# A change to a kernel

A Trainium2 kernel in raw Bass. Each change is traced through the code before it is run; then its result is given, and at the end why.

## The inputs

From the reference program:

~~~python
D_MODEL = 1024
BATCH = 1
SEQ = 1024
DEPTH = 1
DEC_BATCH = 8
DEC_SEQ = 1
PAST_LEN = 8192
PAGE_SIZE = 128
EPS = 1e-6
Q_BLOCK = 128
MLA_HEADS = 8
MLA_NOPE = 64
MLA_ROPE = 32
MLA_V = 64
Q_LORA = 256
KV_LORA = 128
ROPE_BASE = 10000.0
MLA_SCALE = (MLA_NOPE + MLA_ROPE) ** -0.5
DSA_HEADS = 8
DSA_HEAD_DIM = 64
DSA_SCALE = DSA_HEAD_DIM ** -0.5
IDX_HEADS = 8
IDX_DIM = 64
IDX_TOPK_MAX = 256
REL_BUCKETS = 32
REL_MAX_DIST = 128
N_EXPERTS = 64
TOP_K = 6
N_GROUPS = 8
TOPK_GROUPS = 4
D_EXPERT = 256
D_SHARED = 256
ROUTED_SCALE = 2.5
EXPERT_BLOCK = 128
MLA_OUT = MLA_HEADS * MLA_V
DSA_OUT = DSA_HEADS * DSA_HEAD_DIM
MIX_WIDTH = MLA_OUT + DSA_OUT
IN_SIZES = (Q_LORA, KV_LORA, MLA_ROPE, DSA_OUT, DSA_OUT, DSA_OUT, IDX_HEADS * IDX_DIM, IDX_DIM, IDX_HEADS)
D_IN = Q_LORA + KV_LORA + MLA_ROPE + 3 * DSA_OUT + IDX_HEADS * IDX_DIM + IDX_DIM + IDX_HEADS
kernel_name = 'hymba_mla_dsa_moe_adaln_step'
~~~

## The kernel

This version passes the check below. Parts that the changes do not touch are left out, as marked.

~~~python
import math
from contextlib import ExitStack
import numpy as np
import concourse.bass as bass
from concourse import mybir
F32 = mybir.dt.float32
I32 = mybir.dt.int32
U32 = mybir.dt.uint32
BF16 = mybir.dt.bfloat16
ALU = mybir.AluOpType
ACT = mybir.ActivationFunctionType
AX = mybir.AxisListType
RMAX = bass.bass_isa.ReduceOp.max
P = 128
D = 1024
KD = D // P
SEQ, NS, PAST, PAGE = 1024, 8, 8192, 128
NT = SEQ // P
NTOK = SEQ + NS
# ... lines 20 to 28 left out
NE, TK, NG, TKG, DE = 64, 6, 8, 4, 256
# ... lines 30 to 35 left out
NBLK = NE + (NTOK * TK - NE) // P
# ... lines 37 to 103 left out
        def sem(name):
            if name not in sem_cache:
                sem_cache[name] = nc.alloc_semaphore(name)
            return sem_cache[name]
        stage_name = [""]
        def alloc(ctx):
            def sb(name, shape, dt=F32):
                return ctx.enter_context(nc.sbuf_tensor(stage_name[0] + name, shape, dt))
# ... lines 112 to 114 left out
        sb, _ = alloc(root)
        K = sb("K", [P, CONST.shape[1]])
        G = {"K": K, "c": lambda k: K[:, CONST_AT[k][0]:CONST_AT[k][0] + CONST_AT[k][1]]}
# ... lines 118 to 122 left out
        G["expert"] = sb("expert", [2, P], I32)
        G["nblk"] = sb("nblk", [1, 1], I32)
        G["list"] = sb("list", [P, NBLK], I32)
        for st in (stage_ada, stage_in, stage_mix, stage_prompt, stage_sample, stage_out, stage_dispatch, stage_shared, stage_routed,
                   stage_combine):
# ... lines 128 to 140 left out
def stage_ada(nc, T, G, sem, sb, ps):
# ... lines 142 to 153 left out
    s_k, s_c, s_w = sem("ada_const"), sem("ada_c"), [sem(f"ada_w{i}") for i in range(3)]
# ... lines 155 to 227 left out
def stage_in(nc, T, G, sem, sb, ps):
# ... lines 229 to 234 left out
    junk, st = sb("junk", [P, D]), sb("st", [P, 4, NT + 1])
# ... lines 236 to 239 left out
    s_w, s_x, s_ss, s_rs, s_xn, s_t, s_h, s_p, s_e, s_o, s_eps, s_b = (
# ... lines 241 to 244 left out
    with nc.Block() as block:
# ... lines 246 to 254 left out
        def evac(eng, t, groups):
            R = P if t < NT else NS
            for g in groups:
# ... lines 258 to 263 left out
                else:
                    eng.tensor_copy(pr[t % 2][0:R, a:b], pp[g][0:R, 0:b - a]).then_inc(s_e, 1)
        @block.scalar
        def _(act):
            act.wait_ge(s_eps, 1)
            for t, R in tiles():
# ... lines 270 to 272 left out
                act.activation(junk[0:R, :], x[t % 2][0:R, :], ACT.Square, accum_out=st[0:R, 0, t:t + 1]).then_inc(s_ss, 1)
                act.wait_ge(s_ss, t + 1)
                act.activation(st[0:R, 1, t:t + 1], st[0:R, 0, t:t + 1], ACT.Sqrt, scale=1.0 / D, bias=epst[0:R, 0:1]).then_inc(s_rs, 1)
# ... lines 276 to 278 left out
                act.activation(xn[t % 2][0:R, :], x[t % 2][0:R, :], ACT.Copy, scale=st[0:R, 2, t:t + 1]).then_inc(s_xn, 1)
# ... lines 280 to 314 left out
        def _(dve):
            dve.memset(epst[:, :], EPS).then_inc(s_eps, 1)
            for t, R in tiles():
                dve.wait_ge(s_rs, 2 * t + 1)
                dve.reciprocal(st[0:R, 2, t:t + 1], st[0:R, 1, t:t + 1]).then_inc(s_rs, 1)
# ... lines 320 to 335 left out
def stage_mix(nc, T, G, sem, sb, ps):
# ... lines 337 to 359 left out
    s_w, s_v, s_pr, s_o, s_tr, s_qT, s_ckT, s_q, s_kv = (sem("mx_" + n) for n in
# ... lines 361 to 366 left out
    with nc.Block() as block:
        @block.sync
        def _(sp):
            sp.dma_start(Wq[:, :, :], T["w_q_up"][0].rearrange("(k p) n -> p k n", p=P)).then_inc(s_w, 16)
            sp.dma_start(Wkv[:, :, :], T["w_kv_up"][0].rearrange("p (h n) -> p h n", h=H)).then_inc(s_w, 16)
            for n, g in gains.items():
                sp.dma_start(g[:, :], T[n].to_broadcast([P, g.shape[1]])).then_inc(s_w, 16)
# ... lines 374 to 400 left out
        def _(pool):
            for t, R in tiles():
# ... lines 403 to 427 left out
                pool.sem_inc(s_rd, 1)
        @block.tensor
        def _(pe):
            pe.wait_ge(s_w, 160)
# ... lines 432 to 465 left out
        def _(dve):
            link = serial(dve, s_v)
            dve.memset(eps[:, :], EPS).then_inc(s_vm, 1)
            dve.wait_ge(s_w, 160)
            n = [0]
            def norm(dst, src, cnt, w, gain, R):
                s3 = sq[0:R, 0:cnt * w].rearrange("p (c w) -> p c w", c=cnt)
                link(dve.tensor_tensor(s3, src, src, ALU.mult))
                dve.tensor_reduce(r8[0:R, 0, 0:cnt], s3, AX.X, ALU.add).then_inc(s_root, 1)
# ... lines 475 to 489 left out
            for t, R in tiles():
# ... lines 491 to 497 left out
                dve.sem_inc(s_qT, 1)
                norm(u(ckv[0:R, :]), u(p_[0:R, C_KV:C_KV + KVL]), 1, KVL, gains["g_kv_lora"], R)
                dve.sem_inc(s_qT, 1)
# ... lines 501 to 503 left out
                dve.sem_inc(s_qT, 2)
# ... lines 505 to 521 left out
                dve.sem_inc(s_rows, 1)
                dve.sem_inc(s_rd, 1)
# ... lines 524 to 544 left out
def index_and_select(nc, T, G, sem, sb, ps, kiT, U, bias, FIRST, widths, at):
# ... lines 546 to 559 left out
    s_k, s_wi, s_q, s_s, s_r, s_a, s_v, s_b, s_bd = (sem("ix_" + n) for n in ("k", "wi", "q", "s", "relu", "acc", "v", "bias", "biasd"))
    s_bit = sem("ix_bit")
    with nc.Block() as block:
# ... lines 563 to 596 left out
        def _(act):
            n = 0
            for j in range(NSEL):
                for h in range(H):
                    w = widths[FIRST + j]
                    act.wait_ge(s_s, n + 1)
                    if n >= 2:
                        act.wait_ge(s_a, n - 1)
# ... lines 605 to 610 left out
        def _(dve):
# ... lines 612 to 617 left out
            for j in range(NSEL):
                w = widths[FIRST + j]
                u = U[:, at[FIRST + j]:at[FIRST + j] + w]
                for h in range(H):
                    dve.wait_ge(s_r, n + 1)
                    if n:
                        dve.wait_ge(s_a, n)
                    if h == 0:
                        dve.tensor_scalar(u, rl[n % 2][:, 0:w], wi[:, j, h:h + 1], None, ALU.mult).then_inc(s_a, 1)
                    else:
                        dve.scalar_tensor_tensor(out=u, in0=rl[n % 2][:, 0:w], scalar=wi[:, j, h:h + 1], in1=u,
                                                 op0=ALU.mult, op1=ALU.add).then_inc(s_a, 1)
                    n += 1
            dve.wait_ge(s_a, n)
# ... lines 632 to 648 left out
            dve.sem_inc(s_bit, 1)
# ... lines 650 to 681 left out
def attend(nc, T, G, sem, sb, ps, U, bias, FIRST, widths, at):
# ... lines 683 to 701 left out
    s_k, s_vv, s_S, s_nm, s_P, s_T, s_evd, s_eva, s_O, s_on, s_row, s_mb, s_st, s_mx = (sem("at_" + n) for n in names)
# ... lines 703 to 711 left out
    with nc.Block() as block:
# ... lines 713 to 793 left out
        def evac(eng, n, odd):
            for gi in range(gfirst[n], gfirst[n + 1]):
                if gi % 2 == odd:
                    _, b0, cnt = groups[gi]
                    eng.wait_ge(s_T, gi + 1)
                    if n >= 2:
                        eng.wait_ge(s_O, n - 1)
                    dst = PT[n % 2][:, b0:b0 + cnt, :].rearrange("p a q -> p (a q)")
                    if odd:
                        eng.activation(dst, pT[1][:, 0:cnt * P], ACT.Copy).then_inc(s_eva, 1)
                    else:
                        eng.tensor_copy(dst, pT[0][:, 0:cnt * P]).then_inc(s_evd, 1)
# ... lines 806 to 821 left out
        def _(dve):
            dve.wait_ge(s_row, 2)
            nmx = [0]
            def scale_and_max(n):
# ... lines 826 to 848 left out
                dve.tensor_reduce(mx[:, k, 2:3], mxp[:, k, 0:len(parts)], AX.X, ALU.max, negate=True).then_inc(s_nm, 1)
            def norm(n):
                i, g, h = items[n]
                dve.wait_ge(s_O, n + 1)
                dve.reciprocal(rs[:, n % 2:n % 2 + 1], mx[:, n % 2, 3:4]).then_inc(s_st, 1)
                dve.wait_ge(s_st, n + 1)
# ... lines 855 to 868 left out
    def sb(name, shape, dt=F32):
        return ctx.enter_context(nc.sbuf_tensor(name, shape, dt))
# ... lines 871 to 890 left out
def sample_index(nc, T, G, sem, sb, ps, pages, pagef, SD):
# ... lines 892 to 900 left out
    s_pg, s_q, s_w, s_pi, s_z, s_qt, s_qb, s_T, s_evd, s_eva, s_u, s_S, s_R, s_v, s_a = (
# ... lines 902 to 908 left out
    with nc.Block() as block:
        @block.sync
        def _(sp):
# ... lines 912 to 915 left out
            for b in range(NS):
                sp.dma_start(WB[64 * (b % 2):64 * (b % 2) + 64, b // 2, :],
                             T["wi"][SEQ + b:SEQ + b + 1, :].to_broadcast([64, H])).then_inc(s_w, 16)
            sp.wait_ge(s_z, 1)
# ... lines 920 to 925 left out
        def _(pool):
# ... lines 927 to 929 left out
            pool.sem_inc(s_z, 1)
            pool.wait_ge(s_pg, 16)
            for pr in range(NP2):
                if pr >= 2:
                    pool.wait_ge(s_T, 17 * (pr - 1))
                pool.indirect_dma_start(out=KI[pr % 2][:, 0:PAGE, :].rearrange("p s d -> p (s d)"), out_offset=None, in_=idx_pages,
                                        in_offset=bass.IndirectOffsetOnAxis(ap=pages[:, pr:pr + 1], axis=0)).then_inc(s_k[pr % 2], 16)
# ... lines 937 to 974 left out
        def evac(eng, u):
            if u < len(uses):
                eng.wait_ge(s_T, u + 1)
                if u >= 2:
                    eng.wait_ge(s_S, u - 1)
                r = P if uses[u][1] < 16 else 64
                w = 512 if uses[u][1] < 16 else P
                if u % 2:
                    eng.activation(KT[1][0:r, 0:w], pT[1][0:r, 0:w], ACT.Copy).then_inc(s_eva, 1)
                else:
                    eng.tensor_copy(KT[0][0:r, 0:w], pT[0][0:r, 0:w]).then_inc(s_evd, 1)
        @block.scalar
        def _(act):
            for u, (pr, k) in enumerate(uses):
                if u % 2 == 0:
                    evac(act, u + 1)
                if k % 4 == 3 or k == 16:
                    b = nb(u)
                    act.wait_ge(s_S, u + 1)
                    if b >= 2:
                        act.wait_ge(s_a, b - 1)
# ... lines 996 to 1003 left out
        def _(dve):
# ... lines 1005 to 1008 left out
            dve.wait_ge(s_w, 16 * NS)
# ... lines 1010 to 1013 left out
            dve.sem_inc(s_qb, 1)
            evac(dve, 0)
            for u, (pr, k) in enumerate(uses):
                if u % 2:
                    evac(dve, u + 1)
                if k % 4 == 3 or k == 16:
# ... lines 1020 to 1025 left out
                    dve.tensor_reduce(SD[:, pr, s0:s0 + m], r, AX.X, ALU.add).then_inc(s_a, 1)
            dve.wait_ge(s_a, 5 * NP2)
            link(dve.tensor_tensor(SD[:, :, PAGE], SD[:, :, PAGE], c("fresh_neg").to_broadcast([P, NP2]), ALU.add))
def sample_mla(nc, T, G, sem, sb, ps, pagef):
# ... lines 1030 to 1074 left out
    with nc.Block() as block:
        @block.sync
        def _(sp):
# ... lines 1078 to 1083 left out
            sp.wait_ge(s_z, 1)
# ... lines 1085 to 1096 left out
        def _(pool):
# ... lines 1098 to 1101 left out
            pool.sem_inc(s_z, 1)
            pool.wait_ge(s_idx, 1)
            for pr in range(NP2):
                if pr:
                    pool.wait_ge(s_pv, pr)
                pool.indirect_dma_start(out=KR[:, 0:PAGE, :].rearrange("p s d -> p (s d)"), out_offset=None, in_=kr_rows,
                                        in_offset=bass.IndirectOffsetOnAxis(ap=kidx[:, pr:pr + 1], axis=0)).then_inc(s_kr, 16)
                for j in range(8):
                    pool.indirect_dma_start(out=L[:, 16 * j:16 * j + 16, :].rearrange("p s d -> p (s d)"), out_offset=None, in_=lat_rows,
                                            in_offset=bass.IndirectOffsetOnAxis(ap=idx[:, pr, j:j + 1], axis=0)).then_inc(s_l[j], 16)
# ... lines 1112 to 1195 left out
        def evac(eng, u):
# ... lines 1197 to 1199 left out
            eng.wait_ge(s_T, u + 1)
            if u >= 3:
                v = u - 3
                if uses[v][2] < 0:
                    eng.wait_ge(s_rr, sum(1 for x in uses[:v + 1] if x[2] < 0))
                else:
                    eng.wait_ge(s_KN, kn0[v] + uses[v][3])
            r = ROPE if (k < 0 and ch == 8) else P
            if u % 2:
                eng.activation(LT[u % 3][0:r, 0:cnt * P], pT[1][0:r, 0:cnt * P], ACT.Copy).then_inc(s_eva, 1)
            else:
                eng.tensor_copy(LT[u % 3][0:r, 0:cnt * P], pT[0][0:r, 0:cnt * P]).then_inc(s_evd, 1)
# ... lines 1212 to 1234 left out
        def _(dve):
# ... lines 1236 to 1242 left out
            dve.sem_inc(s_idx, 1)
            link(dve.tensor_tensor(qs[:, :, 0:NOPE], qs[:, :, 0:NOPE], gkn[:, :].unsqueeze(1).to_broadcast([NS, H, NOPE]), ALU.mult))
            dve.sem_inc(s_qt, 1)
# ... lines 1246 to 1253 left out
            dve.sem_inc(s_qt, 1)
            dve.wait_ge(s_pp, 2)
            link(dve.tensor_copy(QT[:, :, :], pN[0][:, 0:64].rearrange("p (h b) -> p b h", h=H)))
            dve.sem_inc(s_qt, 1)
            evac(dve, 0)
            for u, (pr, ch, k, cnt) in enumerate(uses):
                if u % 2 == 1 and u not in last_use:
                    evac(dve, u + 1)
                if k >= 0:
                    for a in range(cnt):
                        kn = kn0[u] + a
                        dve.wait_ge(s_sq, kn + 1)
                        dve.tensor_reduce(ssq[:, 16 * ch + 4 * k + a, :], SQ[kn % 2][:, :].rearrange("p (h d) -> p h d", h=H),
                                          AX.X, ALU.add).then_inc(s_red, 1)
                if u in chunk_end:
# ... lines 1269 to 1277 left out
                    dve.sem_inc(s_nrc, 1)
                if u in last_use:
# ... lines 1280 to 1285 left out
                    dve.tensor_reduce(m8[:, :], num[:, :, :].rearrange("p s h -> p h s"), AX.X, ALU.max).then_inc(s_mx, 1)
# ... lines 1287 to 1289 left out
                    dve.sem_inc(s_am, 1)
# ... lines 1291 to 1302 left out
                    dve.sem_inc(s_mx, 1)
# ... lines 1304 to 1313 left out
def sample_select(nc, T, G, sem, sb, ps, pagef, SD, gpos, grow):
# ... lines 1315 to 1319 left out
    cnt, goal, pos, sgn, thr, need, pre = (sb("z" + n, [P, NP2]) for n in ("cnt", "goal", "pos", "sgn", "thr", "need", "pre"))
# ... lines 1321 to 1330 left out
    pC, pL, pG = ps("zC"), ps("zL"), ps("zG")
    s_v, s_c, s_p, s_bit, s_bp, s_ab, s_l, s_lc, s_o, s_i, s_t = (sem("dz_" + n) for n in ("v", "c", "p", "bit", "bp", "ab", "l", "lc", "o", "i", "t"))
    per = NP2 + 4
    with nc.Block() as block:
        @block.tensor
        def _(pe):
# ... lines 1337 to 1354 left out
            pe.transpose(pG[:, 16:32], ld[1][:, :], c("ident")[0:16, 0:16]).then_inc(s_t, 1)
# ... lines 1356 to 1364 left out
        def _(dve):
# ... lines 1366 to 1373 left out
            dve.sem_inc(s_c, 1)
# ... lines 1375 to 1382 left out
            dve.sem_inc(s_bit, 1)
# ... lines 1384 to 1403 left out
            dve.sem_inc(s_c, 1)
# ... lines 1405 to 1410 left out
            dve.sem_inc(s_c, 1)
# ... lines 1412 to 1420 left out
            dve.sem_inc(s_c, 1)
# ... lines 1422 to 1435 left out
            for pr in range(NP2):
# ... lines 1437 to 1449 left out
                dve.sem_inc(s_ab, 1)
# ... lines 1451 to 1456 left out
def sample_dsa(nc, T, G, sem, sb, ps, gpos, grow):
# ... lines 1458 to 1473 left out
    s_b, s_kk, s_vv, s_v, s_m, s_M, s_p, s_e, s_o, s_n, s_r, s_c, s_st, s_dn = (
        sem("dy_" + n) for n in ("b", "k", "vv", "v", "m", "M", "p", "e", "o", "n", "r", "c", "st", "dn"))
# ... lines 1476 to 1478 left out
    with nc.Block() as block:
        @block.sync
        def _(sp):
# ... lines 1482 to 1488 left out
            sp.dma_start(T["omix"][SEQ:NTOK, 512:1024], orow[:, :]).then_inc(s_st, 16)
            sp.wait_ge(s_st, 16)
        @block.gpsimd
        def _(pool):
            for j in range(16):
                pool.indirect_dma_start(out=KS[:, j, :], out_offset=None, in_=k_rows,
                                        in_offset=bass.IndirectOffsetOnAxis(ap=grow[:, j:j + 1], axis=0)).then_inc(s_k1[j], 16)
            for j in range(16):
                pool.indirect_dma_start(out=VS[:, j, :], out_offset=None, in_=v_rows,
                                        in_offset=bass.IndirectOffsetOnAxis(ap=grow[:, j:j + 1], axis=0)).then_inc(s_vv, 16)
# ... lines 1499 to 1505 left out
        def _(dve):
# ... lines 1507 to 1515 left out
            for h in range(H):
                link(dve.tensor_tensor(M2[:, :, :], M[:, :, :], rd[:, :, h].unsqueeze(1).to_broadcast([P, 16, n]), ALU.mult))
                link(dve.tensor_reduce(mx[:, :, h], M2[:, :, :], AX.X, ALU.add))
            link(dve.tensor_tensor(mx[:, :, :], mx[:, :, :], rel[:, 0, :].unsqueeze(1).to_broadcast([P, 16, H]), ALU.add))
            for b in range(NS):
                link(dve.tensor_tensor(prod[0][:, :], kb[:, b, :], qb[:, b, :], ALU.mult))
                link(dve.tensor_reduce(sf[:, b, :], prod[0][:, :].rearrange("p (h d) -> p h d", h=H), AX.X, ALU.add))
            for j in range(16):
                dve.wait_ge(s_k1[j], 16)
                link(dve.tensor_tensor(prod[j % 2][:, :], KS[:, j, :], qb[:, j // 2, :], ALU.mult))
                link(dve.tensor_reduce(S[:, j, :], prod[j % 2][:, :].rearrange("p (h d) -> p h d", h=H), AX.X, ALU.add))
# ... lines 1527 to 1530 left out
            dve.sem_inc(s_m, 1)
# ... lines 1532 to 1536 left out
            dve.sem_inc(s_m, 1)
# ... lines 1538 to 1540 left out
            dve.sem_inc(s_p, 1)
# ... lines 1542 to 1574 left out
def stage_out(nc, T, G, sem, sb, ps):
    c = G["c"]
    Wo = sb("Wo", [P, KD, D])
    Wr = sb("Wr", [P, KD, NE])
# ... lines 1579 to 1583 left out
    h2 = [sb(f"h2{i}", [P, D]) for i in range(2)]
    mT = [sb(f"mT{i}", [P, KD, P]) for i in range(2)]
    hT = sb("hT", [P, KD, P])
    junk, st, epst = sb("ojunk", [P, D]), sb("ost", [P, 3, NT + 1]), sb("oeps", [P, 1])
    lg = G["lg"]
    pT, pY, pR = [ps(f"oT{i}") for i in range(4)], [ps("oY0"), ps("oY1")], ps("oR")
    names = ("w", "m", "mt", "mte", "y", "x1", "ss", "rt", "rr", "h", "ht", "hte", "r", "lg", "v", "z", "he")
    s_w, s_m, s_mt, s_mte, s_y, s_x1, s_ss, s_rt, s_rr, s_h, s_ht, s_hte, s_r, s_lg, s_v, s_z, s_he = (sem("ou_" + n) for n in names)
    s_in, s_st = [sem("ou_i0"), sem("ou_i1")], [sem("ou_s0"), sem("ou_s1")]
    xp, xs = T["x_prompt"][0], T["x_sample"].rearrange("b s d -> (b s) d")
    with nc.Block() as block:
        @block.sync
        def _(sp):
# ... lines 1597 to 1601 left out
            for t, R in tiles():
# ... lines 1603 to 1607 left out
                if t == 0:
                    sp.dma_start(Wo[:, :, :], T["w_out"][0].rearrange("(k p) n -> p k n", p=P)).then_inc(s_w, 16)
        @block.gpsimd
        def _(pool):
            for t, R in tiles():
# ... lines 1613 to 1617 left out
                pool.dma_start(T["x1"][t * P:t * P + R, :], x1[t % 2][0:R, :]).then_inc(s_st[t % 2], 16)
                pool.dma_start(T["h2"][t * P:t * P + R2, :], h2[t % 2][0:R2, :]).then_inc(s_st[t % 2], 16)
            pool.dma_start(T["h2"][(NT + 1) * P:(NT + 2) * P, :], h2[NT % 2][:, :]).then_inc(s_st[0], 16)
            pool.wait_ge(s_st[0], 32 * 5 + 16)
            pool.wait_ge(s_st[1], 32 * 4)
        @block.tensor
        def _(pe):
            def turn_mix(t, R):
# ... lines 1626 to 1628 left out
                for k in range(KD):
                    m = pe.transpose(pT[k // 4][:, (k % 4) * P:(k % 4) * P + R], mi[t % 2][0:R, k * P:(k + 1) * P], c("ident")[0:R, 0:R])
                    if k % 4 == 3:
                        m.then_inc(s_mt, 1)
            def out(t, R):
                pe.wait_ge(s_mte, 2 * (t + 1))
                if t == 0:
                    pe.wait_ge(s_w, 16)
                else:
                    pe.wait_ge(s_x1, 2 * t)
                for n in range(2):
                    for k in range(KD):
                        m = pe.matmul(pY[n][0:R, :], mT[t % 2][:, k, 0:R], Wo[:, k, n * 512:(n + 1) * 512], start=(k == 0), stop=(k == KD - 1))
                    m.then_inc(s_y, 1)
            def route(t, R):
# ... lines 1644 to 1646 left out
                for k in range(KD):
                    m = pe.transpose(pT[2 + k // 4][:, (k % 4) * P:(k % 4) * P + R], h2[t % 2][0:R, k * P:(k + 1) * P], c("ident")[0:R, 0:R])
# ... lines 1649 to 1653 left out
                for k in range(KD):
                    m = pe.matmul(pR[0:R, 0:NE], hT[:, k, 0:R], Wr[:, k, :], start=(k == 0), stop=(k == KD - 1))
# ... lines 1656 to 1665 left out
        def _(act):
            def mt(t, R):
                for n in range(2):
                    act.wait_ge(s_mt, 2 * t + n + 1)
                    if t >= 2:
                        act.wait_ge(s_y, 2 * (t - 1))
# ... lines 1672 to 1678 left out
            act.wait_ge(s_z, 1)
            mt(*tiles()[0])
            for t, R in tiles():
# ... lines 1682 to 1688 left out
                act.activation(junk[0:R, :], x1[t % 2][0:R, :], ACT.Square, accum_out=st[0:R, 0, t:t + 1]).then_inc(s_ss, 1)
                act.wait_ge(s_ss, t + 1)
                act.activation(st[0:R, 1, t:t + 1], st[0:R, 0, t:t + 1], ACT.Sqrt, scale=1.0 / D, bias=epst[0:R, 0:1]).then_inc(s_rt, 1)
            ht(*tiles()[NT])
        @block.vector
        def _(dve):
            link = serial(dve, s_v)
            link(dve.memset(epst[:, :], EPS))
            dve.sem_inc(s_z, 1)
# ... lines 1698 to 1702 left out
            for t, R in tiles():
                a = 0 if t < NT else 1
                if t >= 2:
                    dve.wait_ge(s_st[t % 2], 32 * (t // 2))
                    dve.wait_ge(s_ht, 2 * (t - 1))
                if t == NT:
                    link(dve.memset(h2[t % 2][:, :], 0.0))
                dve.wait_ge(s_in[t % 2], 32 * (t // 2 + 1))
                for n in range(2):
                    sl = slice(n * 512, (n + 1) * 512)
                    dve.wait_ge(s_y, 2 * t + n + 1)
                    link(dve.tensor_tensor(x1[t % 2][0:R, sl], pY[n][0:R, :], mod["ga"][a][0:R, sl], ALU.mult))
                    dve.tensor_tensor(x1[t % 2][0:R, sl], x1[t % 2][0:R, sl], xi[t % 2][0:R, sl], ALU.add).then_inc(s_x1, 1)
                if t:
                    dve.wait_ge(s_r, t)
                    dve.tensor_copy(lg[0:P, t - 1, :], pR[0:P, 0:NE]).then_inc(s_lg, 1)
                dve.wait_ge(s_rt, t + 1)
                link(dve.reciprocal(st[0:R, 2, t:t + 1], st[0:R, 1, t:t + 1]))
                link(dve.scalar_tensor_tensor(out=h2[t % 2][0:R, :], in0=x1[t % 2][0:R, :], scalar=st[0:R, 2, t:t + 1], in1=A[a][0:R, :],
                                              op0=ALU.mult, op1=ALU.mult))
                dve.tensor_tensor(h2[t % 2][0:R, :], h2[t % 2][0:R, :], mod["sf"][a][0:R, :], ALU.add).then_inc(s_h, 1)
            dve.wait_ge(s_r, NT + 1)
            dve.tensor_copy(lg[0:NS, NT, :], pR[0:NS, 0:NE]).then_inc(s_lg, 1)
def stage_dispatch(nc, T, G, sem, sb, ps):
    c, lg = G["c"], G["lg"]
    NTT = NT + 1
    sh = [P, NTT, NE]
    SC, BI, S1, S2, SEL, GT, SV = (sb("g" + n, sh) for n in ("SC", "BI", "S1", "S2", "SEL", "GT", "SV"))
    br, ones, tot, car, pre = sb("gbr", [P, NE]), sb("gone", [P, NE]), sb("gtot", sh), sb("gcar", sh), sb("gpre", sh)
# ... lines 1732 to 1734 left out
    nb, nbi, be = sb("gnb", [P, NE]), sb("gnbi", [P, NE], I32), sb("gbe", [P, NE])
    eb, ebT = sb("geb", [P, 2]), sb("gebT", [2, P])
    tok = sb("gtok", [P, NTT], I32)
    tokf = sb("gtokf", [P, NTT])
    zl = sb("gzl", [NBLK, P], I32)
    li, lf = sb("gli", [NBLK, P], I32), sb("glf", [NBLK, P])
# ... lines 1741 to 1743 left out
    s_in, s_v, s_sg, s_sel, s_cnt, s_z, s_zd, s_eb, s_ebt, s_sl, s_sc, s_li, s_lf, s_lt, s_m = (sem("gd_" + n) for n in names)
    W = NTT * NE
    f = lambda a: a[:, :, :].rearrange("p t e -> p (t e)")
    with nc.Block() as block:
        @block.sync
        def _(sp):
            sp.dma_start(br[:, :], T["b_router"].to_broadcast([P, NE])).then_inc(s_in, 16)
            sp.wait_ge(s_z, 1)
            sp.dma_start(T["slot_tok"].rearrange("(b p) o -> b (p o)", p=P), zl[:, :]).then_inc(s_zd, 16)
# ... lines 1753 to 1755 left out
        def _(act):
            act.activation(SC[:, :, :], lg[:, :, :], ACT.Sigmoid).then_inc(s_sg, 1)
        @block.gpsimd
        def _(pool):
            pool.wait_ge(s_zd, 16)
            pool.wait_ge(s_sl, 1)
            for t in range(NTT):
                R = P if t < NT else NS
                for k in range(TK):
                    pool.indirect_dma_start(out=T["slot_tok"], out_offset=bass.IndirectOffsetOnAxis(ap=G["slot"][0:R, t, k:k + 1], axis=0),
                                            in_=tok[0:R, t:t + 1], in_offset=None).then_inc(s_sc, 16)
        @block.tensor
        def _(pe):
# ... lines 1769 to 1774 left out
            pe.transpose(pE[0:2, 0:P], eb[:, :], c("ident")).then_inc(s_ebt, 1)
            pe.wait_ge(s_lf, 1)
            pe.transpose(pL[:, 0:NBLK], lf[:, :], c("ident")[0:NBLK, 0:NBLK]).then_inc(s_lt, 1)
        @block.vector
        def _(dve):
            link = serial(dve, s_v)
            link(dve.memset(zl[:, :], 0))
            dve.sem_inc(s_z, 1)
# ... lines 1783 to 1786 left out
            dve.wait_ge(s_sg, 1)
            link(dve.tensor_tensor(BI[:, :, :], SC[:, :, :], br[:, :].unsqueeze(1).to_broadcast(sh), ALU.add))
            g4 = lambda a: a[:, :, :].rearrange("p t (g e) -> p t g e", g=NG)
            bc = lambda a: a[:, :, :].unsqueeze(3).to_broadcast([P, NTT, NG, NE // NG])
            link(dve.tensor_reduce(m1[:, :, :], g4(BI), AX.X, ALU.max))
            link(dve.tensor_tensor(g4(S1), g4(BI), bc(m1), ALU.is_equal))
            link(dve.tensor_reduce(cn[:, :, :], g4(S1), AX.X, ALU.add))
            link(dve.scalar_tensor_tensor(out=S1[:, :, :], in0=S1[:, :, :], scalar=NEG, in1=BI[:, :, :], op0=ALU.mult, op1=ALU.add))
            link(dve.tensor_reduce(m2[:, :, :], g4(S1), AX.X, ALU.max))
# ... lines 1796 to 1806 left out
            link(dve.tensor_reduce(gr[:, :, :], pw[:, :, :, :], AX.X, ALU.add))
# ... lines 1808 to 1815 left out
            link(dve.tensor_reduce(need[:, :], S1[:, :, :], AX.X, ALU.add))
# ... lines 1817 to 1823 left out
            dve.sem_inc(s_sel, 1)
            link(dve.tensor_tensor(GT[:, :, :], SC[:, :, :], S1[:, :, :], ALU.mult))
            link(dve.tensor_reduce(sums[:, :], GT[:, :, :], AX.X, ALU.add))
# ... lines 1827 to 1832 left out
            link(dve.tensor_copy(f(pre)[:, 0:512], pC[:, :]))
            link(dve.tensor_copy(f(pre)[:, 512:W], pD[:, 0:W - 512]))
# ... lines 1835 to 1839 left out
            link(dve.tensor_scalar(nbi[:, :], nbi[:, :], 7, None, ALU.arith_shift_right))
            link(dve.tensor_copy(nb[:, :], nbi[:, :]))
            link(dve.tensor_tensor_scan(be[:, :], ones[:, :], nb[:, :], 0.0, ALU.mult, ALU.add))
            link(dve.tensor_scalar(S1[:, 0, :], be[:, :], c("part"), 0.0, ALU.is_le, ALU.add, accum_out=eb[:, 0:1]))
            link(dve.tensor_scalar(eb[:, 0:1], eb[:, 0:1], float(NE - 1), None, ALU.min))
            link(dve.tensor_copy(eb[:, 1:2], be[:, NE - 1:NE]))
            dve.sem_inc(s_eb, 1)
            link(dve.tensor_tensor(nb[:, :], be[:, :], nb[:, :], ALU.subtract))
            link(dve.tensor_scalar(nb[:, :], nb[:, :], float(P), 1.0, ALU.mult, ALU.add))
            link(dve.tensor_tensor(SV[:, :, :], pre[:, :, :], car[:, :, :], ALU.add))
            link(dve.tensor_tensor(SV[:, :, :], SV[:, :, :], nb[:, :].unsqueeze(1).to_broadcast(sh), ALU.add))
            link(dve.tensor_tensor(SV[:, :, :], SV[:, :, :], SEL[:, :, :], ALU.mult))
            for t in range(NTT):
                link(dve.max(slotf[:, t, :], SV[:, t, :]))
            for k in range(TK):
                link(dve.tensor_tensor(S2[:, :, :], SV[:, :, :], slotf[:, :, k:k + 1].to_broadcast(sh), ALU.is_equal))
                link(dve.tensor_tensor(S2[:, :, :], S2[:, :, :], GT[:, :, :], ALU.mult))
                link(dve.tensor_reduce(G["gate"][:, :, k], S2[:, :, :], AX.X, ALU.add))
            link(dve.tensor_scalar(slotf[:, :, :], slotf[:, :, :], -1.0, 0.0, ALU.add, ALU.max))
            link(dve.tensor_copy(G["slot"][:, :, :], slotf[:, :, :]))
            dve.sem_inc(s_sl, 1)
            dve.wait_ge(s_ebt, 1)
            link(dve.tensor_copy(G["expert"][:, :], pE[0:2, 0:P]))
            dve.wait_ge(s_li, 16)
            link(dve.tensor_copy(lf[:, :], li[:, :]))
            dve.sem_inc(s_lf, 1)
            dve.wait_ge(s_lt, 1)
            link(dve.tensor_copy(G["list"][:, :], pL[:, 0:NBLK]))
    with nc.Block() as block:
        @block.sync
        def _(sp):
            sp.dma_start(G["nblk"][0:1, :], G["expert"][1:2, 0:1]).then_inc(s_m, 16)
# ... lines 1872 to 2032 stand in the diff
            if shared:
                for u in range(2):
                    sp.wait_ge(s_st[u], 16 * n_pairs + 16)
            else:
                used = sp.value_load(G["nblk"][0:1, 0:1], min_val=0, max_val=NBLK)
                with sp.Fori(0, n_pairs) as i:
                    with sp.If(i * 2 < used):
                        for u in range(2):
                            sp.wait_ge(s_st[u], i * 16 + 32)
                        sp.sem_inc(s_z, 1)
                    with sp.If((n_pairs - 1 - i) * 2 >= used):
                        sp.wait_ge(s_zd, i * 16 + 16)
                        sp.sem_inc(s_z, 1)
def stage_shared(nc, T, G, sem, sb, ps):
    swiglu_blocks(nc, T, G, sem, sb, ps, "sh_", (NT + 2) // 2, True)
def stage_routed(nc, T, G, sem, sb, ps):
    swiglu_blocks(nc, T, G, sem, sb, ps, "ex_", NBLK // 2, False)
def stage_combine(nc, T, G, sem, sb, ps):
    acc = [sb(f"cacc{i}", [P, D]) for i in range(2)]
    x1 = [sb(f"cx1{i}", [P, D]) for i in range(2)]
    E = [sb(f"cE{i}", [P, TK, D]) for i in range(2)]
    gf, gfs = sb("cgf", [P, D]), sb("cgfs", [NS, D])
    s_m, s_v, s_r = sem("cb_m"), sem("cb_v"), sem("cb_r")
    s_in, s_e, s_o = ([sem(f"cb_{n}{i}") for i in range(2)] for n in ("in", "e", "o"))
    y_p, y_s = T["o0"][0], T["o1"].rearrange("b s d -> (b s) d")
    with nc.Block() as block:
        @block.sync
        def _(sp):
            sp.dma_start(gf[:, :], T["mod"][NS:NC9, 5 * D:6 * D].to_broadcast([P, D])).then_inc(s_m, 16)
            sp.dma_start(gfs[:, :], T["mod"][0:NS, 5 * D:6 * D]).then_inc(s_m, 16)
            for t, R in tiles():
                if t >= 2:
                    sp.wait_ge(s_o[t % 2], 16 * (t // 2))
                sp.dma_start(acc[t % 2][0:R, :], T["ysh"][t * P:t * P + R, :]).then_inc(s_in[t % 2], 16)
                sp.dma_start(x1[t % 2][0:R, :], T["x1"][t * P:t * P + R, :]).then_inc(s_in[t % 2], 16)
        @block.gpsimd
        def _(pool):
            for t, R in tiles():
                if t >= 2:
                    pool.wait_ge(s_r, t - 1)
                for k in range(TK):
                    pool.indirect_dma_start(out=E[t % 2][0:R, k, :], out_offset=None, in_=T["yblk"],
                                            in_offset=bass.IndirectOffsetOnAxis(ap=G["slot"][0:R, t, k:k + 1], axis=0)).then_inc(s_e[t % 2], 16)
        @block.scalar
        def _(act):
            for t, R in tiles():
# ... lines 2079 to 2095 left out
_INS = ['x_prompt', 'x_sample', 'cache_mla_latent', 'cache_mla_krope', 'cache_dsa_k', 'cache_dsa_v', 'cache_idx_k',
        'page_table', 'c_prompt', 'c_sample', 'rel_bias', 'w_ada', 'b_ada', 'g_attn_norm', 'w_in', 'g_q_lora', 'w_q_up',
        'g_kv_lora', 'w_kv_up', 'g_mla_qn', 'g_mla_qr', 'g_mla_kn', 'g_mla_kr', 'g_dsa_q', 'g_dsa_k', 'w_out', 'g_ffn_norm',
        'w_router', 'b_router', 'w_e_gu', 'w_e_down', 'w_s_gu', 'w_s_down']
_OUTS = [(1, SEQ, D), (NS, 1, D), (1, 1, SEQ, KVL), (1, 1, SEQ, ROPE), (1, 1, SEQ, H, 64), (1, 1, SEQ, H, 64),
         (1, 1, SEQ, IDX), (1, NS, 1, KVL), (1, NS, 1, ROPE), (1, NS, 1, H, 64), (1, NS, 1, H, 64), (1, NS, 1, IDX)]
_SCRATCH = {"mod": (NC9, 6 * D), "p": (NTOK, D_IN), "wi": (NTOK, H), "vm": (NTOK, 512), "vd": (NTOK, 512), "qm": (NTOK, H * QK),
            "qd": (NTOK, 512), "qmT": (H, QK, NTOK), "kmT": (H, QK, NTOK), "tdT": (13, P, NTOK), "mixT": (D, NTOK), "x1": (NTOK, D),
            "h2": ((NT + 2) * P, D), "yblk": (SLOTS, D), "ysh": ((NT + 2) * P, D), "score": (SEQ, SEQ), "omix": (NTOK, D), "pad": (2, P),
            "dpos": (NS // 2, 32, 16), "drow": (NS // 2, 32, 16)}
def kernel(**inputs):
# ... lines 2107 to 2109 left out
    arrays, T = {}, {}
# ... lines 2111 to 2113 left out
        T[name] = nc.dram_tensor(f"in_{name}", a.shape, mybir.dt.from_np(a.dtype), kind="ExternalInput").ap()
# ... lines 2115 to 2119 left out
        T[name] = nc.dram_tensor(f"s_{name}", shape, F32).ap()
    T["slot_tok"] = nc.dram_tensor("s_slot_tok", (SLOTS, 1), I32).ap()
# ... lines 2122 to 2126 left out
~~~

## The check

Each version is built for the chip and then run in the instruction-level simulator with its race detector on. The run must end, and the outputs must be finite and agree with the reference within bounds. A version can fail by a data race, a semaphore race, a deadlock, NaN or inf, wrong values, a read of memory that it has not written, or a refusal by the build. The simulator fills memory that was never written with NaN and refuses most reads of bytes that still belong to an earlier tile.

## Change 1, to the kernel above

~~~diff
--- before.py
+++ after.py
@@ -1872,161 +1872,170 @@
             sp.wait_ge(s_m, 16)
 def swiglu_blocks(nc, T, G, sem, sb, ps, pre, n_pairs, shared):
     c = G["c"]
-    WG = [sb(f"{pre}WG{i}", [P, KD, 2 * DE]) for i in range(2)]
-    WD = [sb(f"{pre}WD{i}", [P, 2, D]) for i in range(2)]
-    X = [sb(f"{pre}X{i}", [P, D]) for i in range(2)]
+    GU0, Y0, XT0 = 4, 7, 7
+    WG = [sb(f"{pre}WG{i}", [P, KD, 2 * DE]) for i in range(1 if shared else 4)]
+    WD = [sb(f"{pre}WD{i}", [P, 2, D]) for i in range(1 if shared else 4)]
+    X = [sb(f"{pre}X{i}", [P, D]) for i in range(4)]
     XT = [sb(f"{pre}XT{i}", [P, KD, P]) for i in range(2)]
     sg = [sb(f"{pre}sg{i}", [P, DE]) for i in range(2)]
     av = [sb(f"{pre}av{i}", [P, DE]) for i in range(2)]
     AT = [sb(f"{pre}AT{i}", [P, 2, P]) for i in range(2)]
     Y = [sb(f"{pre}Y{i}", [P, D]) for i in range(2)]
-    ix = [sb(f"{pre}ix{i}", [P, 1], I32) for i in range(2)]
+    ix = [sb(f"{pre}ix{i}", [P, 1], I32) for i in range(4)]
     pX, pG, pA, pY = [ps(pre + "pX0"), ps(pre + "pX1")], [ps(pre + "pG0"), ps(pre + "pG1")], ps(pre + "pA"), [ps(pre + "pY0"), ps(pre + "pY1")]
     names = ("ix", "xt", "xea", "xed", "gu", "sg", "a1", "a", "at", "ate", "y", "yea", "yed", "k")
     s_ix, s_xt, s_xea, s_xed, s_gu, s_sg, s_a1, s_a, s_at, s_ate, s_y, s_yea, s_yed, s_k = (sem(pre + n) for n in names)
-    s_w, s_wd, s_x, s_st = ([sem(f"{pre}{n}{i}") for i in range(2)] for n in ("w", "wd", "x", "st"))
+    s_w, s_wd, s_x = ([sem(f"{pre}{n}{i}") for i in range(4)] for n in ("w", "wd", "x"))
+    s_st = [sem(f"{pre}st{i}") for i in range(2)]
     s_z, s_zd = sem(pre + "z"), sem(pre + "zd")
     zero = None if shared else sb(pre + "zero", [P, D])
     out = T["ysh"] if shared else T["yblk"]
-    def run(eng, body):
+    def run(eng, pair):
         if shared:
-            with eng.Fori(0, n_pairs) as i:
-                body(i)
+            with eng.Fori(0, n_pairs // 2) as i:
+                for q in range(2):
+                    pair(i, q)
+            if n_pairs % 2:
+                pair(n_pairs // 2, 0)
         else:
             used = eng.value_load(G["nblk"][0:1, 0:1], min_val=0, max_val=NBLK)
-            with eng.Fori(0, n_pairs) as i:
-                with eng.If(i * 2 < used):
-                    body(i)
+            with eng.Fori(0, n_pairs // 2) as i:
+                for q in range(2):
+                    with eng.If(i * 4 + 2 * q < used):
+                        pair(i, q)
     with nc.Block() as block:
         @block.sync
         def _(sp):
-            def body(i):
-                where = []
+            if shared:
+                sp.dma_start(WG[0][:, :, :], T["w_s_gu"].rearrange("a (k p) n -> p (a k) n", p=P)).then_inc(s_w[0], 16)
+                sp.dma_start(WD[0][:, :, :], T["w_s_down"].rearrange("a (k p) n -> p (a k) n", p=P)).then_inc(s_wd[0], 16)
+                def rows(i, q):
+                    for u in range(2):
+                        b = 2 * q + u
+                        sp.wait_ge(s_xt, (i * 4 + b) * 2 + 1)
+                        sp.dma_start(X[b][:, :], T["h2"].rearrange("(t p) d -> t p d", p=P)[bass.ds(i * 4 + b, 1)]
+                                     .rearrange("a p d -> p (a d)")).then_inc(s_x[b], 16)
+                run(sp, rows)
+                return
+            def weights(i, q):
                 for u in range(2):
-                    if shared:
-                        where.append((T["w_s_gu"], T["w_s_down"]))
-                    else:
-                        e = sp.value_load(G["expert"][0:1, bass.ds(i * 2 + u, 1)], min_val=0, max_val=NE - 1)
-                        where.append((T["w_e_gu"][0, bass.ds(e, 1)], T["w_e_down"][0, bass.ds(e, 1)]))
-                if shared:
-                    sp.wait_ge(s_xt, i * 4 + 1)
-                    for u in range(2):
-                        sp.dma_start(X[u][:, :], T["h2"].rearrange("(t p) d -> t p d", p=P)[bass.ds(i * 2 + u, 1)]
-                                     .rearrange("a p d -> p (a d)")).then_inc(s_x[u], 16)
-                sp.wait_ge(s_gu, i * 2 + 1)
-                for u in range(2):
-                    sp.dma_start(WG[u][:, :, :], where[u][0].rearrange("a (k p) n -> p (a k) n", p=P)).then_inc(s_w[u], 16)
-                sp.wait_ge(s_y, i * 4 + 1)
-                for u in range(2):
-                    sp.dma_start(WD[u][:, :, :], where[u][1].rearrange("a (k p) n -> p (a k) n", p=P)).then_inc(s_wd[u], 16)
-            if shared:
-                run(sp, body)
-                return
+                    b = 2 * q + u
+                    e = sp.value_load(G["expert"][0:1, bass.ds(i * 4 + b, 1)], min_val=0, max_val=NE - 1)
+                    sp.wait_ge(s_gu, i * 4 + b + 1)
+                    sp.dma_start(WG[b][:, :, :], T["w_e_gu"][0, bass.ds(e, 1)].rearrange("a (k p) n -> p (a k) n", p=P)).then_inc(s_w[b], 16)
+                    sp.wait_ge(s_y, (i * 4 + b) * 2 + 1)
+                    sp.dma_start(WD[b][:, :, :], T["w_e_down"][0, bass.ds(e, 1)].rearrange("a (k p) n -> p (a k) n", p=P)).then_inc(s_wd[b], 16)
+            used = sp.value_load(G["nblk"][0:1, 0:1], min_val=0, max_val=NBLK)
+            with sp.Fori(0, n_pairs // 2) as i:
+                for q in range(2):
+                    with sp.If(i * 4 + 2 * q < used):
+                        weights(i, q)
             sp.wait_ge(s_z, 1)
-            used = sp.value_load(G["nblk"][0:1, 0:1], min_val=0, max_val=NBLK)
             with sp.Fori(0, n_pairs) as i:
-                with sp.If(i * 2 < used):
-                    body(i)
                 with sp.If((n_pairs - 1 - i) * 2 >= used):
                     sp.dma_start(out.rearrange("(q u p) d -> q p u d", u=2, p=P)[bass.ds(n_pairs - 1 - i, 1)].rearrange("a p u d -> p (a u) d"),
                                  zero[:, :].unsqueeze(1).to_broadcast([P, 2, D])).then_inc(s_zd, 16)
         if not shared:
             @block.gpsimd
             def _(pool):
-                def body(i):
+                def gather(i, q):
                     for u in range(2):
-                        pool.wait_ge(s_ix, i * 2 + u + 1)
+                        b = 2 * q + u
+                        pool.wait_ge(s_xt, (i * 4 + b) * 2 + 1)
+                        pool.tensor_copy(ix[b][:, :], G["list"][:, bass.ds(i * 4 + b, 1)]).then_inc(s_ix, 1)
+                        pool.wait_ge(s_ix, i * 4 + b + 1)
                         pool.sem_inc(s_k, 1)
-                        pool.indirect_dma_start(out=X[u][:, :], out_offset=None, in_=T["h2"],
-                                                in_offset=bass.IndirectOffsetOnAxis(ap=ix[u][:, 0:1], axis=0)).then_inc(s_x[u], 16)
-                run(pool, body)
+                        pool.indirect_dma_start(out=X[b][:, :], out_offset=None, in_=T["h2"],
+                                                in_offset=bass.IndirectOffsetOnAxis(ap=ix[b][:, 0:1], axis=0)).then_inc(s_x[b], 16)
+                run(pool, gather)
         @block.tensor
         def _(pe):
-            for s in (s_xt, s_gu, s_at, s_y):
-                pe.sem_inc(s, 1)
-            def body(i):
+            for s, start in ((s_xt, XT0), (s_gu, GU0), (s_at, 1), (s_y, Y0)):
+                pe.sem_inc(s, start)
+            def pair(i, q):
+                n0 = i * 4 + 2 * q
                 for u in range(2):
-                    pe.wait_ge(s_x[u], i * 16 + 16)
+                    pe.wait_ge(s_x[2 * q + u], i * 16 + 16)
                     for n in range(2):
-                        pe.wait_ge(s_xea if n == 0 else s_xed, i * 2 + u + 1)
+                        pe.wait_ge(s_xea if n == 0 else s_xed, n0 + u + 1)
                         for k in range(4):
-                            m = pe.transpose(pX[n][:, k * P:(k + 1) * P], X[u][:, (4 * n + k) * P:(4 * n + k + 1) * P], c("ident"))
+                            m = pe.transpose(pX[n][:, k * P:(k + 1) * P], X[2 * q + u][:, (4 * n + k) * P:(4 * n + k + 1) * P], c("ident"))
                         m.then_inc(s_xt, 1)
                 for u in range(2):
-                    pe.wait_ge(s_w[u], i * 16 + 16)
-                    pe.wait_ge(s_xea, i * 2 + u + 1 + 1)
-                    pe.wait_ge(s_xed, i * 2 + u + 1 + 1)
-                    pe.wait_ge(s_a, i * 2 + 1)
+                    w = 0 if shared else 2 * q + u
+                    pe.wait_ge(s_w[w], 16 if shared else i * 16 + 16)
+                    pe.wait_ge(s_xea, n0 + u + 1 + 1)
+                    pe.wait_ge(s_xed, n0 + u + 1 + 1)
+                    pe.wait_ge(s_a, n0 + 1)
                     for k in range(KD):
-                        m = pe.matmul(pG[u][:, :], XT[u][:, k, :], WG[u][:, k, :], start=(k == 0), stop=(k == KD - 1))
+                        m = pe.matmul(pG[u][:, :], XT[u][:, k, :], WG[w][:, k, :], start=(k == 0), stop=(k == KD - 1))
                     m.then_inc(s_gu, 1)
                 for u in range(2):
-                    pe.wait_ge(s_a, i * 2 + u + 1 + 1)
-                    pe.wait_ge(s_ate, i * 2 + u + 1)
+                    w = 0 if shared else 2 * q + u
+                    pe.wait_ge(s_a, n0 + u + 1 + 1)
+                    pe.wait_ge(s_ate, n0 + u + 1)
                     for k in range(2):
                         m = pe.transpose(pA[:, k * P:(k + 1) * P], av[u][:, k * P:(k + 1) * P], c("ident"))
                     m.then_inc(s_at, 1)
-                    pe.wait_ge(s_ate, i * 2 + u + 1 + 1)
-                    pe.wait_ge(s_wd[u], i * 16 + 16)
+                    pe.wait_ge(s_ate, n0 + u + 1 + 1)
+                    pe.wait_ge(s_wd[w], 16 if shared else i * 16 + 16)
                     for n in range(2):
-                        pe.wait_ge(s_yea if n == 0 else s_yed, i * 2 + u + 1)
+                        pe.wait_ge(s_yea if n == 0 else s_yed, n0 + u + 1)
                         for k in range(2):
-                            m = pe.matmul(pY[n][:, :], AT[u][:, k, :], WD[u][:, k, n * 512:(n + 1) * 512], start=(k == 0), stop=(k == 1))
+                            m = pe.matmul(pY[n][:, :], AT[u][:, k, :], WD[w][:, k, n * 512:(n + 1) * 512], start=(k == 0), stop=(k == 1))
                         m.then_inc(s_y, 1)
-            run(pe, body)
+            run(pe, pair)
         @block.scalar
         def _(act):
             for s in (s_xea, s_yea):
                 act.sem_inc(s, 1)
             for u in range(2):
                 act.dma_start(T["pad"][u:u + 1, :], c("iota")[0:1, :]).then_inc(s_st[u], 16)
-            def body(i):
+            def pair(i, q):
+                n0 = i * 4 + 2 * q
                 for u in range(2):
-                    act.wait_ge(s_xt, i * 4 + 2 * u + 1 + 1)
-                    act.wait_ge(s_gu, i * 2 + 1)
+                    act.wait_ge(s_xt, (n0 + u) * 2 + 1 + XT0)
+                    act.wait_ge(s_gu, n0 + u - 2 + 1 + GU0)
                     act.activation(XT[u][:, 0:4, :], pX[0][:, :].rearrange("p (k r) -> p k r", k=4), ACT.Copy).then_inc(s_xea, 1)
                 for u in range(2):
-                    act.wait_ge(s_gu, i * 2 + u + 1 + 1)
-                    act.wait_ge(s_a1, i * 2 + 1)
+                    act.wait_ge(s_gu, n0 + u + 1 + GU0)
+                    act.wait_ge(s_a1, n0 + 1)
                     act.activation(sg[u][:, :], pG[u][:, 0:DE], ACT.Sigmoid).then_inc(s_sg, 1)
                 for u in range(2):
-                    act.wait_ge(s_y, i * 4 + 2 * u + 1 + 1)
-                    act.wait_ge(s_st[u], i * 16 + 16)
+                    act.wait_ge(s_y, (n0 + u) * 2 + 1 + Y0)
+                    act.wait_ge(s_st[u], (i * 2 + q) * 16 + 16)
                     act.activation(Y[u][:, 0:512], pY[0][:, :], ACT.Copy).then_inc(s_yea, 1)
-                    act.wait_ge(s_yea, i * 2 + u + 1 + 1)
-                    act.wait_ge(s_yed, i * 2 + u + 1 + 1)
-                    act.dma_start(out.rearrange("(t p) d -> t p d", p=P)[bass.ds(i * 2 + u, 1)].rearrange("a p d -> p (a d)"),
+                    act.wait_ge(s_yea, n0 + u + 1 + 1)
+                    act.wait_ge(s_yed, n0 + u + 1 + 1)
+                    act.dma_start(out.rearrange("(t p) d -> t p d", p=P)[bass.ds(n0 + u, 1)].rearrange("a p d -> p (a d)"),
                                   Y[u][:, :]).then_inc(s_st[u], 16)
-            run(act, body)
+            run(act, pair)
         @block.vector
         def _(dve):
             for s in (s_xed, s_a1, s_a, s_ate, s_yed):
                 dve.sem_inc(s, 1)
             if not shared:
                 dve.memset(zero[:, :], 0.0).then_inc(s_z, 1)
-            def body(i):
-                if not shared:
-                    for u in range(2):
-                        dve.wait_ge(s_xt, i * 4 + 1)
-                        dve.tensor_copy(ix[u][:, :], G["list"][:, bass.ds(i * 2 + u, 1)]).then_inc(s_ix, 1)
+            def pair(i, q):
+                n0 = i * 4 + 2 * q
                 for u in range(2):
-                    dve.wait_ge(s_xt, i * 4 + 2 * u + 2 + 1)
-                    dve.wait_ge(s_gu, i * 2 + 1)
+                    dve.wait_ge(s_xt, (n0 + u) * 2 + 2 + XT0)
+                    dve.wait_ge(s_gu, n0 + u - 2 + 1 + GU0)
                     dve.tensor_copy(XT[u][:, 4:8, :], pX[1][:, :].rearrange("p (k r) -> p k r", k=4)).then_inc(s_xed, 1)
                 for u in range(2):
-                    dve.wait_ge(s_sg, i * 2 + u + 1)
+                    dve.wait_ge(s_sg, n0 + u + 1)
                     dve.tensor_tensor(sg[u][:, :], sg[u][:, :], pG[u][:, 0:DE], ALU.mult).then_inc(s_a1, 1)
-                    dve.wait_ge(s_a1, i * 2 + u + 1 + 1)
-                    dve.wait_ge(s_at, i * 2 + 1)
+                    dve.wait_ge(s_a1, n0 + u + 1 + 1)
+                    dve.wait_ge(s_at, n0 + 1)
                     dve.tensor_tensor(av[u][:, :], sg[u][:, :], pG[u][:, DE:2 * DE], ALU.mult).then_inc(s_a, 1)
                 for u in range(2):
-                    dve.wait_ge(s_at, i * 2 + u + 1 + 1)
-                    dve.wait_ge(s_y, i * 4 + 1)
+                    dve.wait_ge(s_at, n0 + u + 1 + 1)
+                    dve.wait_ge(s_y, n0 * 2 + Y0)
                     dve.tensor_copy(AT[u][:, :, :], pA[:, 0:2 * P].rearrange("p (k r) -> p k r", k=2)).then_inc(s_ate, 1)
-                    dve.wait_ge(s_y, i * 4 + 2 * u + 2 + 1)
-                    dve.wait_ge(s_st[u], i * 16 + 16)
+                    dve.wait_ge(s_y, (n0 + u) * 2 + 2 + Y0)
+                    dve.wait_ge(s_st[u], (i * 2 + q) * 16 + 16)
                     dve.tensor_copy(Y[u][:, 512:D], pY[1][:, :]).then_inc(s_yed, 1)
-            run(dve, body)
+            run(dve, pair)
     with nc.Block() as block:
         @block.sync
         def _(sp):
~~~

### Trace

**Step 1. The hunks.**
- Constants: `GU0, Y0, XT0 = 4, 7, 7` become preset values.
- Buffers: WG and WD go from 2 slots to 4 (1 when shared). X and ix go from 2 to 4. PSUM tiles are unchanged.
- Semaphores: `s_w`, `s_wd`, `s_x` become four each; `s_st` stays at two.
- `run`: walks `n_pairs // 2` trips of two pairs, with a shared tail.
- sync: shared weights load once; routed weights load per block; zero stores follow in a loop of their own.
- gpsimd: takes over the copy of `G["list"]` into `ix`.
- tensor, scalar, vector: block number n = 4i+2q+u, and new thresholds.

**Step 2. Are all blocks still visited?** NTOK = 1032, so the printed NBLK is 64 + 6128//128 = 111, while the routed loop has no odd tail. The passing zero store does `out.rearrange("(q u p) d -> q p u d", u=2, p=P)` on yblk, whose row count must therefore be a multiple of 256. That points to a later rounding of NBLK in a left-out line, the nearest even count being 112. Then n_pairs = 56, the loop has 28 trips, and blocks 0..111 are covered. The rounding line itself is not shown. Shared: n_pairs = (8+2)//2 = 5, so two trips give pairs 0..3 and `pair(n_pairs // 2, 0)` gives i=2, q=0, n0=8, blocks 8 and 9. h2 and ysh hold ten blocks.

**Step 3. Space.** Per partition, routed: WG 4×16 = 64 KiB, WD 4×8 = 32, X 16, XT 8, sg, av and AT 2 each, Y 8, zero 4, making 138 KiB against 82 before. The width of `K` and some root tiles are left out, so the full total cannot be formed. The Trainium skill's SBUF page gives about 208 KiB usable, leaving roughly 70 KiB for root tiles. Twelve more semaphore names appear over the two stages against the 256 on the core, of which some are reserved; their release between stages is left out.

**Step 4. Weight slots.** Is WG[b] overwritten while being read? SP waits `s_gu >= n+1`. PE presets 4, and block n's last matmul brings it to 5+n. Blocks 0..3 need 1..4 and pass on the preset. Block 4 needs 5, which is block 0's completion, the last user of slot 0. Block 7 needs 8, block 3's completion. WD waits `s_y >= 2n+1`: block 3 needs 7, the preset; block 4 needs 9 = 7+2, both halves of block 0. For the last block, 111, 223 = 7+2·107+2. PE waits `s_w[w] >= i*16+16`, one DMA per slot per trip, and the slot's next DMA starts only after PE consumed the previous one. Two loads never share a semaphore in flight, which meets the DMA page's warning about shared counts.

**Step 5. Shared weights.** WG[0] and WD[0] are each loaded once and PE waits for constant 16. No later write touches them, so no reuse guard is needed. The unused `s_w[1..3]` are never waited on.

**Step 6. X slots.** Both the shared row loads and the gather wait `s_xt >= 2n+1`. Preset 7 lets blocks 0..3 start. Block 4 needs 9, block 0's second transpose group. PE waits `s_x[2q+u] >= i*16+16`; the shared tail gives 48 on slots 0 and 1, their third load.

**Step 7. The moved ix copy.** The vector engine's copy vanished together with its `s_xt` wait. Pool now writes `ix[b]`, increments `s_ix` and waits `s_ix >= n+1` from base 0 before the indirect DMA, so the copy has completed rather than merely been issued. Can ix[b] be overwritten while the previous gather reads it? The copy at n=4 comes after `s_xt >= 9`; PE reached that only after `s_x[0] >= 16`, the full completion of gather 0. `G["list"]` is SBUF, written by `dve.tensor_copy(G["list"][:, :], pL...)` in an earlier block. Pool touches no PSUM, and the int32 copy of small token numbers is exact.

**Step 8. XT and pX.** Scalar waits `s_xt >= 2n+8`: block n's first half makes 7+2n+1. Vector waits 2n+9, the second half. For reuse of XT[u] both wait `s_gu >= n+3`, and block n-2 makes 4+(n-2)+1 = n+3. For n=0 that is 3, below preset 4; n=2 needs 5, block 0. The intermediate `-2` at i=0 sums to 3 in the end; a signed or wrapped sum gives the same number. PE writes pX after `s_xea` or `s_xed` reaches n+1, the copy of block n-1.

**Step 9. pG, sg, av.** `s_a` has preset 1 and becomes n+2 after block n. PE's gate matmul waits n0+1, so all of the previous pair left pG. Scalar waits `s_gu >= n+5`, block n's completion. Does its write to sg[u] collide with the vector's read for av of block n-2? That gate matmul itself waited for `s_a >= n0+1`, after that read. Vector waits `s_at >= n0+1` before writing av, the transposes of block n0-1.

**Step 10. pA, AT, pY, Y.** Vector's AT copy waits `s_y >= 2*n0+7`, both halves of block n0-1 (7+2(n0-1)+2). PE reuses pA only at `s_ate >= n+1`. Scalar's pY[0] read waits 2n+8 and vector's pY[1] read 2n+9, matching each half. PE reuses them at `s_yea` and `s_yed >= n+1`. The engines use different banks of the pY pair.

**Step 11. Stores.** `s_st[u]` is preset to 16 by the pad DMA. Pair p = 2i+q waits 16p+16 and its store makes 16p+32. The closing waits agree: `i*16+32` for routed; 96 for shared, after five stores.

**Step 12. Zero stores moved.** Does SP finishing the weights first create a cycle? Weight waits depend on blocks four earlier, whose weights are already issued, and nothing in this block waits for `s_zd`. Zeroed pairs have 2p >= used and computed pairs 2p < used, so DRAM rows are disjoint. The zero stores were already issued without a wait on `s_zd` between them, and the final one counts them all.

**Step 13. Semaphore order and control.** Presets are issued by the same engine as the later increments, and increments above 1 already occur in `dve.sem_inc(s_qT, 2)`. Each handover count has one incrementing engine. The If conditions agree across engines, since all load `nblk` and compare 4i+2q.

**Step 14. Weighing.** No ordering fault was found. The riskiest new access is Pool's rewrite of ix[b] and the following gather into X[b], closed by `pool.wait_ge(s_xt, (i * 4 + b) * 2 + 1)` and `pool.wait_ge(s_ix, i * 4 + b + 1)`. What remains open is SBUF space, where 56 KiB is added to a partly hidden total, and the hidden parity of n_pairs. The version is expected to pass.

Verdict before the run: it passes the check (chance of passing: 82 in 100).

### Result

The version failed with a semaphore race.

~~~text
SemaphoreRace: SP (I-21568) waits for semaphore $129 ex_zd >= 16, which can be met by SP (I-20918) (incremented it to 16) and also by SP (I-20918) (incremented it to 256): on hardware the wait may pass after either.
~~~

## Trying a fix

The message has SP's I-21568 wait for `ex_zd` >= 16, met by one SP instruction, I-20918, at its increments to 16 and to 256. The wait is the first closing one, `sp.wait_ge(s_zd, i * 16 + 16)` at i = 0; I-20918 is the looped zero store, and 256 = 16 * 16 is its sixteenth execution. Before the change, weight loads and the `s_gu` and `s_y` waits stood between zero stores and after them, so order likely came through SP's rings and PE. Change 1 moved the stores into a loop after all weights, with no wait between stores. Increment 256 is then ordered neither after the wait nor after increment 16; step 12 passed this over. Each store must complete before the next is issued. A wait inside that loop supplies this and keeps the loops split.

~~~diff
--- before.py
+++ after.py
@@ -1936,4 +1936,5 @@
                     sp.dma_start(out.rearrange("(q u p) d -> q p u d", u=2, p=P)[bass.ds(n_pairs - 1 - i, 1)].rearrange("a p u d -> p (a u) d"),
                                  zero[:, :].unsqueeze(1).to_broadcast([P, 2, D])).then_inc(s_zd, 16)
+                    sp.wait_ge(s_zd, i * 16 + 16)
         if not shared:
             @block.gpsimd
~~~

The condition holds for a run of i starting at 0, so store i brings `s_zd` to exactly i * 16 + 16 and the new wait can always be met. Every later increment then follows the counted ones, which also covers the closing waits. No tile, semaphore or count changes. The remaining risk is a second race in the new four-slot handovers, hidden by this stop; the weight, row and gather thresholds recount correctly, so passing is likely. Chance of passing: 87 in 100.

The patched version passed the check.

The pass confirms that ordering each zero store after the previous one's completion removes the race; it was not run on a chip. "Each store must complete before the next is issued" is too strong: a single wait for the total would also serve. The patch gives up the overlap of the zero stores, so it adds more order than the data need. The closing `s_zd` waits are now redundant. What protected the old order rests on inference.

## Why change 1 failed

A wait for at least a count tolerates an uncounted increment if that increment comes after the wait, or after the increments counted; here increment 256 did neither. The DMA page gives the ground: a later DMA's early engine completions can fill an earlier one's count. Before the change, the likely protection was `sp.wait_ge(s_gu, i * 2 + 1)` on later trips, which depended on weights queued behind the stores.

On a chip (not run) no harm follows from the printed lines: intermediate waits gate only `sp.sem_inc(s_z, 1)`, and the last wait needs the full total, so every store has landed.

The trace in hindsight. Step 12 went wrong. It saw the place and wrote "The zero stores were already issued without a wait on `s_zd` between them, and the final one counts them all." That closed the step on what the passing code did, without asking what the move removed. The final total does protect the data, but the check judges each wait, the first of them included.

Step 4 had applied the shared-count warning to the weight loads only; applying it to `s_zd` would have shown the fault. Step 11 tested only the `s_st` half of the closing loop. Step 14's "No ordering fault was found" carried the omission into the verdict, and it left only SBUF space and the parity of n_pairs as open risks. Step 13's remark about one incrementing engine is no defence, since several DMAs from SP on one semaphore are the hazard. The patched version left the handover counts of steps 4 to 11 as they were, and it passed.

To carry over. When a change moves DMAs that share a semaphore, or the waits around them, test every wait on it against each increment that it does not count: that increment must be ordered after the wait or after the increments counted, unless the waiting engine already knows that all of them have landed, as after a single wait for the total. A correct final total does not clear the earlier waits.
